# A change to a kernel

A Trainium2 kernel in raw Bass. Each change is traced through the code before it is run; then its result is given, and at the end why.

## The inputs

From the reference program:

~~~python
D_MODEL = 2048
BATCH = 1
SEQ = 256
DEPTH = 2
CHUNK = 64
N_LEFT_CHUNKS = 8
BAND = (N_LEFT_CHUNKS + 1) * CHUNK
A_HEADS = 16
A_HEAD_DIM = 64
A_WIDTH = A_HEADS * A_HEAD_DIM
MAX_REL = 128
N_REL = 2 * MAX_REL + 1
S5_WIDTH = D_MODEL // 2
S5_GROUP = 16
S5_GROUPS = S5_WIDTH // S5_GROUP
S5_STATE = 64
DT_MIN = 0.001
DT_MAX = 0.1
C_HEADS = 16
C_HEAD_DIM = 128
C_WIDTH = C_HEADS * C_HEAD_DIM
Q_BLOCK = 128
EVEN_MIX = A_WIDTH + S5_WIDTH
W_IN_EVEN = 3 * A_WIDTH + S5_WIDTH + A_WIDTH + S5_WIDTH
W_IN_ODD = 3 * C_WIDTH + C_WIDTH + C_HEADS
N_EVEN = (DEPTH + 1) // 2
N_ODD = DEPTH // 2
EPS = 1e-6
N_EVEN_2 = (DEPTH + 1) // 2
N_ODD_2 = DEPTH // 2
NORM_EPS = 1e-6
NEG_INF = -1e30
FORCE_SCORE = 1e30
TINY = 1e-30
D_A = D_MODEL
A_DK = 128
A_HEADS_2 = D_A // 128
A_DV = D_A // A_HEADS_2
A_QK = A_HEADS_2 * A_DK
A_CHUNK = 64
D_B = D_MODEL
B_HEADS = 16
B_DH = D_B // B_HEADS
B_KV = 4
B_HPG = B_HEADS // B_KV
B_KVW = B_KV * B_DH
CMP_LEN = 32
CMP_STRIDE = 16
SEL_LEN = 64
def setup_inputs(seed=0):
    out = dict(first_inputs(seed))
    for name, value in second_inputs(seed + 1).items():
        if name != "x":
            out[name + "_2"] = value
    return out
def setup_inputs(seed=0):
    import zlib
    import numpy as np
    out = dict(_drawn_inputs(seed))
    spreads = {}
    factors = {'norm_even_g': 3.808,
     's5_lambda_re': 64.0,
     's5_lambda_im': 33.88,
     's5_log_dt': 34.128,
     's5_b_re': 47.48,
     's5_b_im': 48.336,
     's5_c_re': 47.368,
     's5_c_im': 48.808,
     'w_glu': 3.265,
     'b_glu': 33.26,
     'norm_odd_g': 8.0}
    for name, (base, spread) in spreads.items():
        noise = np.random.default_rng([zlib.crc32(name.encode()), seed]).standard_normal(out[name].shape)
        drawn = base * np.exp(spread * noise) if base else spread * noise
        out[name] = __import__('jax').numpy.asarray(drawn.astype(out[name].dtype))
    for name, factor in factors.items():
        out[name] = (out[name] * factor).astype(out[name].dtype)
    return out
~~~

## The kernel

This version passes the check below. Parts that the changes do not touch are left out, as marked.

~~~python
from contextlib import ExitStack
import math
import numpy as np
import concourse.bass as bass
from concourse import mybir
F32 = mybir.dt.float32
U32 = mybir.dt.uint32
ALU = mybir.AluOpType
ACT = mybir.ActivationFunctionType
AX_X = mybir.AxisListType.X
P = 128
T = 256
D = 2048
# ... lines 14 to 18 left out
SLOT = TILES * P
HALF_SLOT = SLOT // 2
CREDIT = 12
PAIRS = 8
HEADS = 16
TWO_HEADS = HEADS // 2
GROUPS = 4
HPG = 4
NCMP = 15
N_BLOCKS = GROUPS * NCMP
EARLY_TILES = 7
FIRST_LATE = 18
CMP_LEN, CMP_STRIDE = 32, 16
RGB = 10
# ... lines 33 to 71 left out
class Steps:
    def __init__(self, eng, sem):
        self.eng, self.sem = eng, sem
        self.base, self.n, self.i, self.per = 0, 0, 0, 0
# ... lines 76 to 79 left out
    def settle(self):
        self.eng.wait_ge(self.sem, self.base + self.i * self.per + self.n)
    def enter(self, i, per):
        self.base, self.n, self.i, self.per = self.base + self.n, 0, i, per
    def leave(self, times):
        assert self.n == self.per, f"{self.sem}: {self.n} steps per turn, not {self.per}"
        self.base, self.n, self.i, self.per = self.base + times * self.per, 0, 0, 0
# ... lines 87 to 92 left out
class Fast:
    def __init__(self, ph, pairs, kh, first, one_set=False):
        self.ph, self.pairs, self.kh, self.first, self.one_set = ph, pairs, kh, first, one_set
    def number(self, i, q):
        return self.first + len(self.pairs) * i + q
# ... lines 98 to 104 left out
        ph.base = units
# ... lines 106 to 127 left out
def program(nc, a, out):
    with ExitStack() as ctx:
        def sb(name, shape, dt=F32):
            return ctx.enter_context(nc.sbuf_tensor(name, shape, dt))
        def signal(name):
            s = ctx.enter_context(nc.semaphore(name))
            signals.append(s)
            return s
# ... lines 136 to 144 left out
        def pcol(name, a0=0, width=None):
            c, w = PARAMS[name]
            return par[:, c + a0:c + a0 + (w - a0 if width is None else width)]
# ... lines 148 to 170 left out
        wide_a = sb("wide_a", [P, 8, T])
        wide_b = sb("wide_b", [P, 8, T])
        wide_c = sb("wide_c", [P, 8, T])
# ... lines 174 to 203 left out
        cmp_in = Phase(1, 28, [Load((5, 6, 0, 1, 2, 4, 6, 5)[n], tiles("w_cmp_in", n), SLOT, 7 * (n // 2) + 6 + n % 2)
# ... lines 205 to 207 left out
        nsa = Phase(GROUPS, 42, [Load(n % 4, tiles("w_nsa", n), SLOT, 7 * (n // 2) + 6 + n % 2) for n in range(12)],
# ... lines 209 to 215 left out
        phases = plan([even1, glu, out1, forget, odd1, out2, hgrn, gates, cmp_in, cmp_w1, nsa, out3,
                       rg, out4])
        cmp_w1.loads[0].free0 = cmp_in.base + 1
        fast1, fast2 = Fast(out1, pairs4, 8, 0), Fast(out2, pairs4, 8, 40)
        fast_h = Fast(hgrn, pairs4, 8, 48, True)
        fast_nsa = Fast(nsa, tuple((2 * n, 2 * n + 1, None) for n in range(6)), 8, 48 + 2 * HEADS + GROUPS, True)
        fast_c = Fast(cmp_in, tuple((2 * n, 2 * n + 1, None) for n in range(4)), 8, 48 + 2 * HEADS, True)
        fast_odd = Fast(odd1, tuple((2 * n, 2 * n + 1, None) for n in range(4)), 8, 8, True)
        fast3, fast_rg = Fast(out3, pairs4, 8, 72 + 2 * HEADS + GROUPS), Fast(rg, pairs4, 8, 88 + 2 * HEADS + GROUPS)
        fast4 = Fast(out4, ((0, 1, 2), (3, 4, 5)), 10, 88 + 2 * HEADS + 2 * RGB + GROUPS)
        mix_flat = mix[:, :, :].rearrange("p k t -> p (k t)")
        wides = [w[:, :, :].rearrange("p k t -> p (k t)") for w in (wide_a, wide_b, wide_c)]
# ... lines 228 to 248 left out
        fast_c.spare, fast_c.spare_slots = [wides[2][:, 0:HALF_SLOT], wides[2][:, HALF_SLOT:SLOT],
                                            wides[0][:, 0:HALF_SLOT]], (3, 3, 3)
        compressed_in = wide_b[:, :, :].rearrange("p (b g) t -> p g b t", g=GROUPS)
# ... lines 252 to 290 left out
        wide_b_flat = wide_b[:, :, :].rearrange("p k t -> p (k t)")
# ... lines 292 to 298 left out
        used = ctx.enter_context(nc.semaphore("used"))
# ... lines 300 to 304 left out
        def done(ph, i, unit):
            return ph.base + i * ph.units + unit
# ... lines 307 to 323 left out
        sums_made, forms_made = signal("sums_made"), signal("forms_made")
        first_read, later_read = signal("first_read"), signal("later_read")
# ... lines 326 to 352 left out
        span_ready, decay_ready, w_low, w_high = (signal(n) for n in (
            "span_ready", "decay_ready", "w_low", "w_high"))
        span_low, decay_low = signal("span_low"), signal("decay_low")
        block_made, value_block_made, first_pair_form, last_form_made = (signal(n) for n in (
            "block_made", "value_block_made", "first_pair_form", "last_form_made"))
        near_made, near_picked, near_summed = (signal(n) for n in ("near_made", "near_picked", "near_summed"))
        blocks_made, att_far, att_ready = (signal(n) for n in ("blocks_made", "att_far", "att_ready"))
# ... lines 360 to 366 stand in the diff
        xc_ready, rg_gated, rg_e, rg_log, rg_r, rg_a, rg_v, rg_s, rgg_tanh, rgg_used, rg_mixed = (
            signal(n) for n in ("xc_ready", "rg_gated", "rg_e", "rg_log", "rg_r", "rg_a", "rg_v", "rg_s", "rgg_tanh",
                                "rgg_used", "rg_mixed"))
        sp_in, sp_exp = signal("sp_in"), signal("sp_exp")
        s5 = sb("s5", [P, 4, 36])
        c_in = sb("c_in", [P, 2, P])
        c_tmp = sb("c_tmp", [P, 4, P])
# ... lines 374 to 379 left out
        fl = wide_a[0:16, 0:4, :]
# ... lines 381 to 384 left out
        Kc = sb("Kc", [P, GROUPS * NCMP])
        Vc = sb("Vc", [16, GROUPS, P])
        vc_cur = sb("vc_cur", [P, P])
        near_c = sb("near_c", [P, 2, NCMP])
        score_c = sb("score_c", [P, 2, NCMP])
        prob_c = sb("prob_c", [P, 2, NCMP])
        probT_c = sb("probT_c", [P, T])
        stat = sb("stat", [P, 4, 2, 3])
        xpad = score[:, :, 0:T + 4]
        apart_sem = ctx.enter_context(nc.semaphore("apart"))
        def apart(eng):
            eng.sem_inc(apart_sem, 1)
        step_sem = {n: ctx.enter_context(nc.semaphore(f"{n}_step")) for n in ("dve", "pool", "act")}
# ... lines 398 to 403 stand in the diff
            dv = wide_a[:, lv, :].rearrange("p (n c m) -> p n c m", c=2, m=m)
            ref = bv[:, :, 0, m - 1:m].to_broadcast([P, P // m, m])
            yield eng.tensor_tensor(dv[:, :, 0, :], ref, bv[:, :, 0, :], ALU.subtract)
            yield eng.tensor_tensor(dv[:, :, 1, :], bv[:, :, 1, :], ref, ALU.subtract)
        @block.sync
        def _(sp):
            def fill(ph, ld, i, first):
# ... lines 411 to 424 left out
                else:
                    back, unit = ld.free_later
                    sp.wait_ge(used, ph.base + (i + back) * ph.units + unit)
# ... lines 428 to 452 left out
        def _(pe):
# ... lines 454 to 492 left out
            def block_products(f, i, q, act, sums, sums_needed, late=None, banks_free=(), hooks=(), begun=0,
                               tokens_out=False, last_form=None):
                ph, kh = f.ph, f.kh
                g = f.number(i, q)
                first, second, third = (bank[f.bank(q) + n][:, 0:P] for n in range(3))
                early, later = slice(0, P), slice(P, T)
# ... lines 499 to 516 left out
                pe.wait_ge(first_read, after(2 * g))
# ... lines 518 to 521 left out
                pe.wait_ge(forms_made, after(2 * g + 1))
                pe.wait_ge(sums_made, after(sums_needed - 2 if late is None else late[3]))
                pe.wait_ge(later_read, after(5 * g - 1))
                run(2, second, form(0), lambda j: sums[1][:, j], True, 0, upto)
                pe.wait_ge(later_read, after(5 * g))
                third_upto = kh if late is None else late[4]
                run(3, third, form(1), lambda j: sums[0][:, j], True, 0, third_upto)
                if late is not None:
# ... lines 530 to 540 left out
                    run(3, third, form(1), lambda j: sums[0][:, j], True, third_upto)
                pe.wait_ge(sums_made, after(sums_needed - 1))
                pe.wait_ge(later_read, after(5 * g + 1))
                run(4, second, block(2), lambda j: sums[2][:, j], False)
                pe.wait_ge(first_read, after(2 * g + 1))
                run(5, first, block(1), lambda j: act(1, j, early), False)
                pe.wait_ge(forms_made, after(2 * g + 2))
                if last_form is not None:
                    pe.wait_ge(*last_form)
                pe.wait_ge(later_read, after(5 * g + 2))
                run(6, second, form(2), lambda j: act(1, j, later), False)
                pe.wait_ge(sums_made, after(sums_needed))
                pe.wait_ge(later_read, after(5 * g + 3))
                run(7, third, block(3), lambda j: sums[3][:, j], False)
# ... lines 555 to 674 left out
            def two_heads(i, first):
                s_base = 2 * PAIRS
                def scores():
                    k_pair = fast_odd.number(i, 1)
                    pe.wait_ge(first_read, after(2 * k_pair + 2))
                    pe.wait_ge(later_read, after(5 * k_pair + 5))
# ... lines 681 to 685 left out
                def mix_values():
                    v_pair = fast_odd.number(i, 2)
                    pe.wait_ge(o_used, after(PAIRS + i))
                    pe.wait_ge(first_read, after(2 * v_pair + 2))
                    pe.wait_ge(later_read, after(5 * v_pair + 5))
# ... lines 691 to 715 left out
            def near_levels(j):
# ... lines 717 to 719 left out
                for lv in range(NEAR):
                    keys, queries = (kk, qs) if lv == NEAR - 1 else (wide_b[:, lv, :], wide_b[:, lv, :])
                    for b in range(2):
                        for r in range(4):
                            tokens = slice(b * P + r * TB, b * P + (r + 1) * TB)
# ... lines 725 to 728 left out
            def wide_levels(j):
                pe.wait_ge(att_ready, after(j))
                for b in range(2):
                    for r in range(2):
                        keys = slice(b * P + r * TB, b * P + (r + 1) * TB)
                        pe.matmul(bank[6][r * TB:(r + 1) * TB, (2 * b) * TB:(2 * b + 2) * TB], wide_b[:, 6, keys],
                                  wide_b[:, 6, b * P + 2 * TB:(b + 1) * P], start=True, stop=True)
                    for r in (0, 2):
                        keys = slice(b * P + r * TB, b * P + (r + 1) * TB)
                        mm = pe.matmul(bank[6][r * TB:(r + 1) * TB, (4 + b) * TB:(5 + b) * TB], wide_b[:, 5, keys],
                                       wide_b[:, 5, keys.stop:keys.stop + TB], start=True, stop=True)
                mm.then_inc(blocks_made, 1)
            def far_keys(j):
                pe.wait_ge(h_mixed, after(j - 1))
                pe.matmul(bank[4][:, 0:P], wide_b[:, 7, 0:P], wide_b[:, 7, P:T], start=True, stop=True)\
                    .then_inc(att_far, 1)
            def attend(j):
                v_pair = fast_h.number(j, 1)
                pe.wait_ge(att_ready, after(j + 1))
                pe.wait_ge(first_read, after(2 * v_pair + 2))
                pe.wait_ge(later_read, after(5 * v_pair + 5))
# ... lines 750 to 767 left out
            def head(i, first, second=False):
                f_pair = fast_h.number(i, 0)
                if first:
# ... lines 771 to 778 left out
                    pe.wait_ge(first_read, after(2 * f_pair + 2))
                    values(hgrn, 0, 2, bank[0])
                    pe.wait_ge(later_read, after(5 * f_pair + 5))
# ... lines 782 to 803 left out
            mm.then_inc(gates_made, 1)
            turn_output(last - 1)
            attend(last)
            for q in range(GROUPS):
                block_products(fast_c, 0, q, of_h, sums_h, 48, None, (),
                               ((6, lambda: turn_output(last, False)),) if q == 0 else ())
            wait_load(pe, nsa, 0, 0)
            pe.wait_ge(first_read, after(2 * fast_nsa.first))
# ... lines 812 to 817 stand in the diff
                    if l % TILES == 0:
                        wait_load(pe, cmp_w1, 0, load)
                    blk = (wide_a, wide_c)[n].rearrange("p k t -> p (k t)")
                    mm = pe.matmul(bank[3][64 * n:64 * n + N_BLOCKS, 0:P], blk[:, l * N_BLOCKS:(l + 1) * N_BLOCKS],
                                   tile(cmp_w1, load, l % TILES), start=l == 0, stop=l == CMP_LEN - 1)
                    if l == CMP_LEN - 1:
                        mm.then_inc(used, 1)
                if l == TILES - 1:
                    mm.then_inc(used, 2)
            def turn_hidden():
                for n in range(2):
                    rows = slice(64 * n, 64 * n + N_BLOCKS)
                    pe.wait_ge(c_hidden, after(n + 1))
                    pe.transpose(bank[(7, 5)[n]][:, 0:N_BLOCKS], w3[rows, 0, 0:P], ident[rows, rows])\
                        .then_inc(c_turned, 1)
            def compress_out():
# ... lines 834 to 836 left out
                pe.matmul(bank[4][:, 0:GROUPS * NCMP], at(9, 0, P), w2[:, 0, 0:GROUPS * NCMP], start=True, stop=True)\
                    .then_inc(c_out, 1)
                pe.wait_ge(c_silu, after(2))
                for g in range(GROUPS):
                    mm = pe.matmul(bank[5][0:NCMP, g * P:(g + 1) * P], w2[:, 1, g * NCMP:(g + 1) * NCMP],
# ... lines 842 to 845 left out
            def all_read(i, q):
                g = fast_nsa.number(i, q)
                pe.wait_ge(first_read, after(2 * g + 2))
                pe.wait_ge(later_read, after(5 * g + 5))
            def scores(i, e):
# ... lines 851 to 854 left out
                pe.matmul(bank[3][:, 0:NCMP + P], low, keys_flat[:, 0:NCMP + P], start=True, stop=True)
                pe.matmul(bank[3][:, NCMP + P:NCMP + 384], high, keys_two[:, 0, :], start=True, stop=True)
                pe.matmul(bank[4][:, 0:P], low, keys_two[:, 1, 0:P], start=True, stop=True)
                pe.matmul(bank[4][:, P:384 + NCMP], high, keys_flat[:, NCMP + T:], start=True, stop=True)\
                    .then_inc(s_ready, 1)
            def turn(i, e):
# ... lines 861 to 863 left out
                for tt in range(2):
                    mm = pe.transpose(bank[5 + tt][0:NCMP, 384:512], prob_c[:, tt, :], ident)
# ... lines 866 to 888 left out
            for i in range(GROUPS):
                group(i, i == 0)
            act = of_mix(range(8), range(8, 16))
            block_products(fast3, 0, 0, act, sums3a, 56, None, (),
                           ((3, lambda: turn(GROUPS - 1, 3)), (5, lambda: mix_values(GROUPS - 1, 3))))
# ... lines 894 to 931 left out
        def _(s):
# ... lines 933 to 949 left out
            def first_reads(f, i, q, dst, added=None, between=None):
                n_pair = f.number(i, q)
                s.wait_ge(used, done(f.ph, i, 7 * q + 1))
                s.wait_ge(later_read, after(5 * n_pair - 1))
                s.activation(kept, bank[f.bank(q)][:, 0:P], ACT.Copy).then_inc(first_read, 1)
                if between is not None:
                    between()
                s.wait_ge(used, done(f.ph, i, 7 * q + 5))
                if added is not None:
                    s.wait_ge(x_added, after(added))
                s.activation(dst[:, 0, 0:P], bank[f.bank(q)][:, 0:P], ACT.Copy).then_inc(first_read, 1)
            def block_reads(f, turns, first, x_before, tail=None, g=None, x_raw=None, scaled=None,
# ... lines 962 to 971 left out
                def turn(n, final, between=None):
                    i = first + n
                    for q in range(2):
                        added = x_before + 2 * i + q
                        first_reads(f, i, q, block_pair, added, None if q else between)
                        if tail is None:
                            continue
                        if final and q:
                            for c in range(2):
                                if c:
# ... lines 982 to 984 left out
                                    s.wait_ge(x_added, after(added + 1))
# ... lines 986 to 995 left out
                        s.wait_ge(x_added, after(added + 1))
# ... lines 997 to 1014 left out
            s.activation(s5t[:, 0, :], pcol("log_dt"), ACT.Exp).then_inc(s5_act, 1)
# ... lines 1016 to 1030 left out
            with s.Fori(0, PAIRS) as i:
                s.wait_ge(used, done(even1, i, 1))
# ... lines 1033 to 1035 left out
                s.wait_ge(used, done(even1, i, 2))
# ... lines 1037 to 1044 left out
                s.wait_ge(used, done(even1, i, 3))
                s.activation(kT[:, :], bank[0][:, 0:T], ACT.Copy).then_inc(k_ready, 1)
                s.wait_ge(used, done(even1, i, 4))
# ... lines 1048 to 1052 left out
                s.wait_ge(used, done(even1, i, 5))
# ... lines 1054 to 1057 left out
                s.wait_ge(used, done(even1, i, 6))
# ... lines 1059 to 1061 left out
            for b in range(8):
                s.wait_ge(used, done(glu, 0, b + 1))
# ... lines 1064 to 1072 left out
            def two_heads(i, first):
# ... lines 1074 to 1082 left out
                s.wait_ge(used, done(odd1, i, 22))
                s.wait_ge(later_read, after(5 * z_pair - 1))
                s.activation(kept, bank[0][:, 0:P], ACT.Copy).then_inc(first_read, 1)
# ... lines 1086 to 1088 left out
                s.wait_ge(used, done(odd1, i, 26))
                s.activation(z_two[:, 0, 0:P], bank[0][:, 0:P], ACT.Copy).then_inc(first_read, 1)
                s.wait_ge(first_read, after(2 * z_pair + 2))
                s.wait_ge(later_read, after(5 * z_pair + 5))
# ... lines 1093 to 1099 left out
            def gate_of(j):
                g_pair = fast_h.number(j, 1)
                s.wait_ge(first_read, after(2 * g_pair + 2))
                s.wait_ge(later_read, after(5 * g_pair + 5))
# ... lines 1104 to 1140 left out
            def query_gate(i):
                s.wait_ge(later_read, after(5 * fast_h.number(i, 0) + 5))
# ... lines 1143 to 1153 left out
            def decays_high(i):
                s.wait_ge(span_ready, after(12 * i + 12))
                s.activation(wide_b[:, 4:8, :], wide_a[:, 4:8, :], ACT.Exp).then_inc(decay_ready, 1)
            def first_head():
# ... lines 1158 to 1161 left out
                s.wait_ge(used, done(hgrn, 0, 8))
                s.activation(value_gate[:, 0, :], bank[0][:, 0:T], ACT.Copy).then_inc(first_read, 2)
                decays_low(0)
                s.wait_ge(used, done(hgrn, 0, 14))
                s.activation(value_gate[:, 1, :], bank[1][:, 0:T], ACT.Copy).then_inc(later_read, 5)
# ... lines 1167 to 1203 left out
            s.wait_ge(gates_made, after(1))
# ... lines 1205 to 1209 left out
            for n in range(2):
                rows = slice(64 * n, 64 * n + N_BLOCKS)
                s.wait_ge(used, done(cmp_w1, 0, 3 + n))
                s.activation(w3[rows, 0, 0:P], bank[3][rows, 0:P], ACT.Copy).then_inc(c_hidden, 1)
            for n in range(2):
                s.wait_ge(c_turned, after(n + 1))
                s.activation(w3[:, 1, n * P:n * P + N_BLOCKS], bank[(7, 5)[n]][:, 0:N_BLOCKS], ACT.Tanh, scale=0.5)\
                    .then_inc(c_tanh, 1)
            s_base, g_base = 2 * PAIRS + HEADS, TWO_HEADS
            def keep_turned(i, e):
                s.wait_ge(pt_ready, after(s_base + 4 * i + e + 1))
                for tt in range(2):
                    s.activation(probT_c[0:NCMP, tt * P:(tt + 1) * P], bank[5 + tt][0:NCMP, 384:512], ACT.Copy)
# ... lines 1223 to 1233 left out
            def gates_of(i, q, heads):
                g = fast_nsa.number(i, q)
                s.wait_ge(first_read, after(2 * g + 2))
                s.wait_ge(later_read, after(5 * g + 5))
# ... lines 1238 to 1240 left out
            def keep_compressed():
                s.wait_ge(c_out, after(1))
                s.activation(Kc[:, :], bank[4][:, 0:GROUPS * NCMP], ACT.Copy).then_inc(c_kept, 1)
                s.wait_ge(c_out, after(2))
                s.activation(Vc[0:NCMP, :, :], bank[5][0:NCMP, :].rearrange("p (g d) -> p g d", g=GROUPS), ACT.Copy)\
# ... lines 1246 to 1261 left out
            with s.Fori(1, GROUPS) as i:
                group(i, False)
            block_reads(fast3, 4, 0, 16, between=lambda: keep_turned(GROUPS - 1, 3))
            block_reads(fast3, 4, 4, 16, 2, pcol("g_odd2"), raw_last)
# ... lines 1266 to 1269 left out
            def rg_block(i, first):
                def of(c, name):
                    return cur[:, 8 * c + RG_COLS[name]:8 * c + RG_COLS[name] + 1]
                x_pair, z_pair = fast_rg.number(i, 0), fast_rg.number(i, 1)
                st.enter(0 if first else i - 1, 1)
                if not first:
                    first_reads(fast_rg, i, 0, xpad[:, :, 4:T + 4], None, lambda: root(i - 1))
                    s.wait_ge(used, done(rg, i, 8))
                    s.wait_ge(later_read, after(5 * z_pair - 1))
                    s.activation(kept, bank[3][:, 0:P], ACT.Copy).then_inc(first_read, 1)
# ... lines 1280 to 1288 left out
                if not first:
                    s.wait_ge(used, done(rg, i, 12))
                    s.activation(z_rg[:, 0, 0:P], bank[3][:, 0:P], ACT.Copy).then_inc(first_read, 1)
# ... lines 1292 to 1298 left out
                s.wait_ge(first_read, after(2 * z_pair + 2))
                s.wait_ge(later_read, after(5 * z_pair + 5))
# ... lines 1301 to 1306 left out
            block_reads(fast4, 4, 0, 32, 3, pcol("g_final2"), h)
            norm(4)
        @block.gpsimd
        def _(g):
# ... lines 1311 to 1325 left out
            g.dma_start(cum_two, rows[0:1].to_broadcast([P, 2, T])).then_inc(cum_in, 16)
# ... lines 1327 to 1335 left out
            with g.Fori(0, TWO_HEADS - 1) as i:
                masks(i)
                g.wait_ge(ck_ready, after(4 * i + 4))
                g.dma_start(cum_two, rows[ds(i + 1, 1)].to_broadcast([P, 2, T])).then_inc(cum_in, 16)
            masks(TWO_HEADS - 1)
            def high_spans(i):
# ... lines 1342 to 1348 left out
                dv = wide_a[:, LEVELS - 1, :].rearrange("p (n c m) -> p n c m", c=2, m=CHUNK)
                last = bv[:, :, 0, CHUNK - 1:CHUNK].to_broadcast([P, 2, CHUNK])
                g.tensor_tensor(dv[:, :, 0, :], last, bv[:, :, 0, :], ALU.subtract).then_inc(span_ready, 1)
                g.tensor_copy(dv[:, :, 1, :], bv[:, :, 1, :]).then_inc(span_ready, 1)
                far = wide_a[:, LEVELS, :]
                c64 = [slice(CHUNK * n, CHUNK * (n + 1)) for n in range(4)]
# ... lines 1355 to 1362 left out
            def high_decays(i):
                kk, qs = w9[:, 0, :], w9[:, 1, :]
                g.wait_ge(decay_ready, after(i + 1))
                g.wait_ge(hq_used, after(i + 1))
                for lv in range(4, LEVELS + 1):
                    m = 1 << lv
                    for c, src in ((0, kk), (1, qs)):
                        dv = wide_b[:, lv, :].rearrange("p (n c m) -> p n c m", c=2, m=m)[:, :, c, :]
                        sv = src.rearrange("p (n c m) -> p n c m", c=2, m=m)[:, :, c, :]
                        g.tensor_tensor(dv, dv, sv, ALU.mult).then_inc(w_high, 1)
# ... lines 1373 to 1378 stand in the diff
            st.mark(g.memset(vc_cur[:, :], 0.0))
            st.mark(g.memset(probT_c[:, :], 0.0))
            st.settle()
            with g.Fori(0, GROUPS) as i:
                st.enter(i, 1)
                g.wait_ge(near_ready, after(3 * HPG * i))
                st.mark(g.tensor_copy(slope[:, :], ccol("slopes")[:, ds(HPG * i, HPG)]))
                g.wait_ge(o_ready, after(o_base + 4 * i))
                for c in (0, NCMP + 2 * T):
                    g.tensor_copy(keys_flat[:, c:c + NCMP], Kc[:, ds(NCMP * i, NCMP)]).then_inc(cur_kv, 1)
                g.tensor_copy(vc_cur[0:NCMP, :], Vc[0:NCMP, ds(i, 1), :].rearrange("p a d -> p (a d)"))\
# ... lines 1390 to 1400 left out
                st.leave(GROUPS)
        @block.vector
        def _(v):
# ... lines 1404 to 1425 left out
            def scale(x_raw, first=None):
                for k, n in ((0, 1), (1, 1), (2, 2), (4, 2), (6, 2), (8, 4), (12, 4)):
                    v.tensor_tensor(h[:, k:k + n, :], x_raw[:, k:k + n, :],
                                    rstd[:, :].unsqueeze(1).to_broadcast([P, n, T]), ALU.mult).then_inc(h_ready, n)
                    if k == 6 and first is not None:
                        v.wait_ge(used, done(first, 0, 1))
                        v.tensor_tensor(bank[0][:, 0:T], bank[0][:, 0:T], rstd[:, :], ALU.mult)\
                            .then_inc(first_scaled, 1)
            def sums(dst, lo, hi, before, only=range(4)):
                at_ = lambda x, n: x[:, :, n * P:(n + 1) * P]
                for n in only:
                    if n == 0:
                        ins = v.tensor_tensor(dst[0], at_(lo, 1), at_(hi, 1), ALU.add)
                    elif n == 1:
                        v.wait_ge(sums_made, after(before + 1))
                        ins = v.tensor_tensor(dst[1], dst[0], at_(lo, 0), ALU.subtract)
                    elif n == 2:
                        ins = v.tensor_tensor(dst[2], at_(lo, 1), at_(lo, 0), ALU.subtract)
                    else:
                        v.wait_ge(sums_made, after(before + 2))
                        ins = v.tensor_tensor(dst[3], at_(hi, 0), dst[1], ALU.subtract)
                    ins.then_inc(sums_made, 1)
            def three_forms(f, i, q, first=False):
# ... lines 1449 to 1451 left out
                if not first:
                    v.wait_ge(used, done(f.ph, i, 7 * q - 4))
# ... lines 1454 to 1460 left out
                for n, ((b11, b21, b12, b22), (t2, t1, t4)) in enumerate(pieces(f, q)):
                    ins = v.tensor_tensor(t2, b22, t1, ALU.subtract)
                    if n == len(pieces(f, q)) - 1:
                        ins.then_inc(forms_made, 1)
                    else:
                        st.mark(ins)
            def fourth_form(f, i, q, first=False):
                g = f.number(i, q)
                v.wait_ge(forms_made, after(2 * g + 1))
                if len(pieces(f, q)) > 1:
                    st.settle()
                if not first:
                    v.wait_ge(used, done(f.ph, i, 7 * q - 1))
# ... lines 1474 to 1476 left out
                for n, ((b11, b21, b12, b22), (t2, t1, t4)) in enumerate(pieces(f, q)):
                    ins = v.tensor_tensor(t4, b21, t2, ALU.subtract)
                    if n == len(pieces(f, q)) - 1:
                        ins.then_inc(forms_made, 1)
                    else:
                        st.mark(ins)
            def first_sum(f, i, q):
                g = f.number(i, q)
                v.wait_ge(used, done(f.ph, i, 7 * q + 2))
                v.wait_ge(first_read, after(2 * g + 1))
                v.wait_ge(later_read, after(5 * g))
                v.tensor_tensor(part_b, bank[f.bank(q) + 1][:, 0:P], kept, ALU.add).then_inc(later_read, 1)
            def two_sums(f, i, q, dst):
                g = f.number(i, q)
                second, third = (bank[f.bank(q) + n][:, 0:P] for n in (1, 2))
                v.wait_ge(used, done(f.ph, i, 7 * q + 4))
                v.tensor_tensor(part_c, second, kept, ALU.add).then_inc(later_read, 1)
                v.wait_ge(later_read, after(5 * g + 2))
                v.tensor_tensor(dst[:, 1, P:T], third, part_c, ALU.add).then_inc(later_read, 1)
# ... lines 1496 to 1498 left out
            def fourth_sum(f, i, q, dst):
                v.wait_ge(used, done(f.ph, i, 7 * q + 6))
                v.tensor_tensor(dst[:, 0, P:T], bank[f.bank(q) + 1][:, 0:P], kept, ALU.add).then_inc(later_read, 1)
            def fifth_sum(f, i, q, dst):
                v.wait_ge(used, done(f.ph, i, 7 * q + 7))
                v.tensor_tensor(dst[:, 1, 0:P], bank[f.bank(q) + 2][:, 0:P], part_b, ALU.add).then_inc(later_read, 1)
            def combine(f, i, q, more, block, tail, between=None, scaled=False, final=False, early=None):
                g = f.number(i, q)
# ... lines 1507 to 1526 left out
                if final:
                    v.wait_ge(first_read, after(2 * g + 2))
                    v.wait_ge(later_read, after(5 * g + 4))
# ... lines 1530 to 1536 left out
                    v.wait_ge(later_read, after(5 * g + 5))
# ... lines 1538 to 1545 left out
                v.wait_ge(first_read, after(2 * g + 2))
                v.wait_ge(later_read, after(5 * g + 5))
# ... lines 1548 to 1591 left out
            v.tensor_tensor(g_both[:, :], pcol("g_final"), pcol("g_even2"), ALU.mult).then_inc(g_made, 1)
# ... lines 1593 to 1595 left out
            v.tensor_tensor(lbt[:, 0, :], pcol("lb"), pcol("lb"), ALU.subtract).then_inc(sp_in, 1)
# ... lines 1597 to 1628 left out
            for k in range(KT):
                if k % 4 == 0:
                    v.wait_ge(x_in[k // 4], 16)
                v.tensor_scalar(raw[:, k, :], x[:, k, :], pcol("g_even", k, 1), None, ALU.mult).then_inc(raw_ready, 1)
# ... lines 1633 to 1746 left out
            for b in range(8):
# ... lines 1748 to 1754 left out
                if b % 4 == 3:
                    v.wait_ge(used, glu.base)
# ... lines 1757 to 1763 left out
            v.wait_ge(used, done(forget, 0, 1))
# ... lines 1765 to 1767 left out
            v.sem_inc(forms_made, 2)
            three_forms(fast_odd, 0, 1)
            for e in range(2):
                v.wait_ge(used, done(odd1, 0, 6 + e))
                copied = v.tensor_tensor(q_two[:, e, :], bank[3 + e][:, 0:T], rstd[:, :], ALU.mult)
                copied.then_inc(later_read if e else first_read, 5 if e else 2)
# ... lines 1774 to 1780 left out
            def two_heads(i, first, last):
                base = 2 * PAIRS + 2 * i
# ... lines 1783 to 1795 left out
                for e in range(2):
                    v.wait_ge(s_ready, after(base + e + 1))
# ... lines 1798 to 1804 left out
                for e in range(2):
                    v.wait_ge(e_ready, after(base + e + 1))
# ... lines 1807 to 1840 left out
            def from_raw(ph, unit, dst, src, sem, times):
                v.wait_ge(used, done(ph, 0, unit))
                v.tensor_tensor(dst, src[:, 0:T], rstd[:, :], ALU.mult).then_inc(sem, times)
            def forget_in(i, raw=False):
                f_pair = fast_h.number(i, 0)
                v.wait_ge(first_read, after(2 * f_pair + 2))
                if not raw:
                    v.wait_ge(later_read, after(5 * f_pair + 4))
# ... lines 1849 to 1875 left out
            def low_decays(i):
                st.settle()
                v.wait_ge(hq_used, after(i + 1))
                for lv in range(4):
# ... lines 1880 to 1882 left out
                    for c, src in ((0, kk), (1, qs)):
                        dv = wide_b[:, lv, :].rearrange("p (n c m) -> p n c m", c=2, m=m)[:, :, c, :]
# ... lines 1885 to 1890 left out
            def pick_levels(j):
# ... lines 1892 to 1894 left out
                mask = ccol("level").bitcast(U32).rearrange("p (l t) -> p l t", l=NEAR).unsqueeze(2)\
                    .to_broadcast([P, NEAR, 2, TB])
# ... lines 1897 to 1908 left out
            def output_norm(j):
# ... lines 1910 to 1918 left out
                for tt in range(2):
                    cols = slice(tt * P, (tt + 1) * P)
# ... lines 1921 to 1923 left out
            def two_forms(i, q, first=False):
# ... lines 1925 to 1928 left out
                else:
                    v.wait_ge(used, done(hgrn, i, 7 * q - 4))
# ... lines 1931 to 1933 left out
                v.tensor_tensor(t2, b22, t1, ALU.subtract).then_inc(forms_made, 2)
# ... lines 1935 to 1937 left out
            def last_form(i):
                v.wait_ge(used, done(hgrn, i, 6))
                (b11, b21, b12, b22), (t2, t1, t4) = pieces(fast_h, 1)[0]
                v.tensor_tensor(t4, b21, t2, ALU.subtract).then_inc(last_form_made, 1)
            def value_block(i):
                (b11, b21, b12, b22), _ = pieces(fast_h, 1)[0]
                v.wait_ge(forms_made, after(2 * fast_h.number(i, 1) + 2))
                v.tensor_tensor(b12, b12, b22, ALU.subtract).then_inc(value_block_made, 1)
            def first_pair_last(i):
                v.wait_ge(forms_made, after(2 * fast_h.number(i, 0) + 2))
                v.wait_ge(used, done(hgrn, i, -1))
# ... lines 1949 to 1984 left out
            v.sem_inc(forms_made, 4)
            from_raw(hgrn, 1, fq[:, 0, :], bank[0], first_read, 2)
# ... lines 1987 to 1991 left out
            from_raw(hgrn, 7, fq[:, 1, :], bank[1], later_read, 5)
# ... lines 1993 to 2006 left out
            (b11, b21, b12, b22), (t2, t1, t4) = pieces(fast_c, 0)[0]
            for n in range(2):
                v.wait_ge(landed[cmp_in.loads[n].slot], cmp_in.loads[n].land0)
            v.wait_ge(used, done(hgrn, HEADS - 1, 10))
            st.mark(v.tensor_tensor(t1, b12, b11, ALU.subtract))
            pick_levels(HEADS - 1)
            st.mark(v.tensor_tensor(b12, b12, b22, ALU.subtract))
            st.settle()
            v.tensor_tensor(t2, b22, t1, ALU.subtract).then_inc(forms_made, 1)
            v.wait_ge(decay_ready, after(HEADS))
# ... lines 2017 to 2031 stand in the diff
                                                   ALU.mult))
            most, all_lengths = slice(0, GROUPS - 1), slice(0, CMP_LEN)
            for q in range(GROUPS):
                pair = fast_c.number(0, q)
                if q:
                    first_sum(fast_c, 0, q)
                if q == 1:
                    v.wait_ge(final_guess, after(1))
                    refine(sq[:, 0, :], ssq[:, :], sq[:, 1, :])
                    final_scale(0, 3)
# ... lines 2042 to 2065 stand in the diff
                v.wait_ge(landed[nsa.loads[n].slot], nsa.loads[n].land0)
                v.wait_ge(used, nsa.scratch_free[5])
            then(v.tensor_tensor(t1, b12, b11, ALU.subtract))
            v.tensor_tensor(t2, b22, t1, ALU.subtract).then_inc(forms_made, 1)
            then(v.tensor_tensor(b12, b12, b22, ALU.subtract))
            v.wait_ge(used, done(cmp_w1, 0, 2))
            sums(sums_nsa, h[:, 0:8, :], h[:, 8:16, :], 48, range(2, 4))
            v.wait_ge(gate_exp, after(1))
# ... lines 2074 to 2076 left out
            def hidden():
                for n in range(2):
                    v.wait_ge(c_tanh, after(n + 1))
                    then(v.scalar_tensor_tensor(w4[:, n, 0:N_BLOCKS], w3[:, 1, n * P:n * P + N_BLOCKS], 1.0,
                                                bank[(7, 5)[n]][:, 0:N_BLOCKS], ALU.add, ALU.mult))
                    v.tensor_scalar(w2[:, n, 0:N_BLOCKS], w4[:, n, 0:N_BLOCKS], 0.5, None, ALU.mult).then_inc(c_silu, 1)
# ... lines 2083 to 2087 left out
            def head_max(i, e):
# ... lines 2089 to 2092 left out
                for tt in range(2):
                    st.mark(v.tensor_tensor_reduce(score_c[:, tt, :], bank[3 + tt][:, (0, 384)[tt]:(0, 384)[tt] + NCMP],
                                                   near_c[:, tt, :], 1.0, -3e38, ALU.add, ALU.max,
                                                   stat[:, 0, tt, 0:1]))
                for b in range(2):
                    for tt, (cols, mask) in enumerate(((slice(0, P), near_low), (slice(P, 384), near_high[:, :]))):
                        at_ = slice(cols.start + (NCMP, 0)[b], cols.stop + (NCMP, 0)[b])
                        st.mark(v.tensor_tensor_reduce(score[:, b, cols], bank[3 + b][:, at_], mask, 1.0, -3e38,
# ... lines 2101 to 2103 left out
            def head_probs(i, e):
# ... lines 2105 to 2107 left out
                for tt in range(2):
                    st.mark(v.scalar_tensor_tensor(prob_c[:, tt, :], prob_c[:, tt, :], stat[:, 3, tt, 0:1],
                                                   ccol("seen_c", tt * NCMP, NCMP), ALU.mult, ALU.mult))
# ... lines 2111 to 2123 left out
            def nsa_group(i, first, last):
# ... lines 2125 to 2151 left out
                if first:
                    v.wait_ge(used, nsa.base)
# ... lines 2154 to 2163 left out
            with v.Fori(1, GROUPS - 1) as i:
                st.enter(i - 1, 57)
                nsa_group(i, False, False)
                st.leave(GROUPS - 2)
            nsa_group(GROUPS - 1, False, True)
            def late_sums(q):
                if q == 0:
                    v.wait_ge(used, out3.base)
                    v.wait_ge(o_used, after(o_base + HEADS))
                sums(sums3b, mix[:, 16:24, :], mix[:, 24:32, :], 56, range(2 * q, 2 * q + 2))
            add_out(fast3, 4, 0, None, True, late_sums, False, lambda: head_out(GROUPS - 1, 3))
# ... lines 2175 to 2178 left out
            def constants(i):
                then(v.tensor_copy(cur[:, 0:16], pcol("rg")[:, ds(16 * i, 16)]))
            def convolve(i):
                x_pair = fast_rg.number(i, 0)
                v.wait_ge(first_read, after(2 * x_pair + 2))
                v.wait_ge(later_read, after(5 * x_pair + 5))
# ... lines 2185 to 2225 left out
            v.sem_inc(forms_made, 4)
            from_raw(rg, 1, x_rg[:, 0, :], bank[0], first_read, 2)
            from_raw(rg, 7, x_rg[:, 1, :], bank[1], later_read, 5)
# ... lines 2229 to 2304 left out
def lay_out(i):
# ... lines 2306 to 2353 left out
    def blocks(w):
        return series(w, [[4 * P * turn + P * n for n in range(4)] for turn in range(4)])
    halves = i["odd_w_out_2"][0].reshape(RGB, 2, P, D).transpose(1, 0, 2, 3)
    most, rest = (halves[:, s].reshape(-1, D) for s in (slice(0, 8), slice(8, RGB)))
# ... lines 2358 to 2397 left out
~~~

## The check

Each version is built for the chip and then run in the instruction-level simulator with its race detector on. The run must end, and the outputs must be finite and agree with the reference within bounds. A version can fail by a data race, a semaphore race, a deadlock, NaN or inf, wrong values, a read of memory that it has not written, or a refusal by the build. The simulator fills memory that was never written with NaN and refuses most reads of bytes that still belong to an earlier tile.

## Change 1, to the kernel above

~~~diff
--- before.py
+++ after.py
@@ -360,7 +360,7 @@
         ho_ready, ho_guess, ho_norm, ht_ready, h_mixed = (signal(n) for n in (
             "ho_ready", "ho_guess", "ho_norm", "ht_ready", "h_mixed"))
         gate_exp = signal("gate_exp")
-        gates_made = signal("gates_made")
+        gates_made, values_windowed = signal("gates_made"), signal("values_windowed")
         cblk_ready, c_tanh, c_silu, c_out, c_kept, c_hidden, c_turned = (signal(n) for n in (
             "cblk_ready", "c_tanh", "c_silu", "c_out", "c_kept", "c_hidden", "c_turned"))
         nkv_ready, near_ready, cur_kv = signal("nkv_ready"), signal("near_ready"), signal("cur_kv")
@@ -398,6 +398,15 @@
         block = ctx.enter_context(nc.Block())
         def after(n):
             return n + CREDIT
+        def blocks(eng, n, lengths, groups):
+            at_, steps = lengths.start, lengths.stop - lengths.start
+            g0, gs = groups.start, groups.stop - groups.start
+            base = wide_b[:, 4 * n + g0, at_:at_ + 1]
+            windows = bass.AP(base.tensor, base.offset, [base.ap[0], [1, steps], [T, gs], [CMP_STRIDE, NCMP]])
+            dst = (wide_a, wide_c)[n][:, :, :].rearrange("p k t -> p (k t)")[:, 0:CMP_LEN * N_BLOCKS]\
+                .rearrange("p (l g n) -> p l g n", l=CMP_LEN, g=GROUPS)[:, lengths, groups]
+            added = pcol(("pe_k", "pe_v")[n])[:, lengths].unsqueeze(2).unsqueeze(3)
+            return eng.tensor_tensor(dst, windows, added.to_broadcast([P, steps, gs, NCMP]), ALU.add)
         def spans(eng, lv):
             m = 1 << lv
             bv = w5[:, 1, :].rearrange("p (n c m) -> p n c m", c=2, m=m)
@@ -812,6 +821,7 @@
             for j in range(EARLY_TILES):
                 pe.matmul(bank[0][:, 0:P], weights(fast_nsa, 0, 0, j), of_h(0, j, slice(0, P)), start=j == 0, stop=False)
             pe.wait_ge(cblk_ready, after(2))
+            pe.wait_ge(values_windowed, after(1))
             for l in range(CMP_LEN):
                 for n in range(2):
                     load = 2 * (l // TILES) + n
@@ -1373,6 +1383,12 @@
             with g.Fori(0, HEADS) as i:
                 high_spans(i)
                 high_decays(i)
+            third = fast_c.number(0, GROUPS - 2)
+            g.wait_ge(first_read, after(2 * third + 2))
+            g.wait_ge(later_read, after(5 * third + 5))
+            g.wait_ge(used, done(cmp_in, 0, 24))
+            g.wait_ge(forms_made, after(2 * fast_c.number(0, GROUPS - 1) + 2))
+            blocks(g, 1, slice(0, CMP_LEN), slice(0, GROUPS - 1)).then_inc(values_windowed, 1)
             g.wait_ge(c_kept, after(2))
             g.wait_ge(ho_ready, after(HEADS))
             o_base, s_base = PAIRS + TWO_HEADS, 2 * PAIRS + HEADS
@@ -2017,15 +2033,6 @@
             fourth_form(fast_c, 0, 0)
             first_sum(fast_c, 0, 0)
             output_norm(HEADS - 1)
-            def blocks(n, lengths, groups):
-                at_, steps = lengths.start, lengths.stop - lengths.start
-                g0, gs = groups.start, groups.stop - groups.start
-                base = wide_b[:, 4 * n + g0, at_:at_ + 1]
-                windows = bass.AP(base.tensor, base.offset, [base.ap[0], [1, steps], [T, gs], [CMP_STRIDE, NCMP]])
-                dst = (wide_a, wide_c)[n][:, :, :].rearrange("p k t -> p (k t)")[:, 0:CMP_LEN * N_BLOCKS]\
-                    .rearrange("p (l g n) -> p l g n", l=CMP_LEN, g=GROUPS)[:, lengths, groups]
-                added = pcol(("pe_k", "pe_v")[n])[:, lengths].unsqueeze(2).unsqueeze(3)
-                return v.tensor_tensor(dst, windows, added.to_broadcast([P, steps, gs, NCMP]), ALU.add)
             def final_scale(k0, k1):
                 for k in range(k0, k1):
                     st.mark(v.scalar_tensor_tensor(x[:, k, :], x[:, k, :], pcol("g_final", k, 1), sq[:, 0, :], ALU.mult,
@@ -2042,24 +2049,23 @@
                 elif q == 2:
                     final_scale(3, 10)
                 elif q == 3:
-                    blocks(0, slice(FIRST_LATE, CMP_LEN), most)
+                    blocks(v, 0, slice(FIRST_LATE, CMP_LEN), most)
                 two_sums(fast_c, 0, q, compressed_in[:, q])
                 if q < GROUPS - 1:
                     three_forms(fast_c, 0, q + 1)
-                else:
-                    blocks(1, all_lengths, most)
                 fourth_sum(fast_c, 0, q, compressed_in[:, q])
                 if q < GROUPS - 1:
                     fifth_sum(fast_c, 0, q, compressed_in[:, q])
                     fourth_form(fast_c, 0, q + 1)
-            blocks(0, slice(0, FIRST_LATE), most)
+            blocks(v, 0, slice(0, FIRST_LATE), most)
             last_pair = fast_c.number(0, GROUPS - 1)
             v.wait_ge(first_read, after(2 * last_pair + 2))
             v.wait_ge(later_read, after(5 * last_pair + 4))
-            blocks(0, all_lengths, slice(GROUPS - 1, GROUPS)).then_inc(cblk_ready, 1)
+            blocks(v, 0, all_lengths, slice(GROUPS - 1, GROUPS)).then_inc(cblk_ready, 1)
             fifth_sum(fast_c, 0, GROUPS - 1, compressed_in[:, GROUPS - 1])
             v.wait_ge(later_read, after(5 * last_pair + 5))
-            blocks(1, all_lengths, slice(GROUPS - 1, GROUPS)).then_inc(cblk_ready, 1)
+            blocks(v, 1, all_lengths, slice(GROUPS - 1, GROUPS)).then_inc(cblk_ready, 1)
+            v.wait_ge(values_windowed, after(1))
             sums(sums_nsa, h[:, 0:8, :], h[:, 8:16, :], 48, range(2))
             (b11, b21, b12, b22), (t2, t1, t4) = pieces(fast_nsa, 0)[0]
             for n in range(2):
~~~

### Trace

1. Hunks in order.
 - Signals: adds `values_windowed` through `signal()`.
 - Program scope: `blocks(eng, n, lengths, groups)`, the old vector-local helper with an engine argument. It reads `wide_b` and `par`, and writes `wide_a` (n=0) or `wide_c` (n=1).
 - PE: one more wait, `values_windowed` at `after(1)`, before the compression matmuls.
 - Pool: after the HEADS loop, waits on `first_read`, `later_read`, `used` and `forms_made`, then `blocks(g, 1, ...)` for groups 0 to 2.
 - Vector: the local helper is removed, and so is the q=3 call `blocks(1, all_lengths, most)`. The remaining calls take `v`. A `values_windowed` wait is added before `sums(sums_nsa, ..., range(2))`.

2. Names and operands. `blocks` needs `wide_a`, `wide_b`, `wide_c`, `pcol`, `T` and `CMP_STRIDE`, all of program or module scope. In the Pool body `g` is the engine and is passed as `eng`; the helper uses `g0` and `gs`, so nothing is shadowed. `most` and `all_lengths` are still defined and used by the vector. All three operands are SBUF, so Pool's lack of a PSUM port does not matter. The operation is an elementwise add, and the fp32 `tensor_tensor` form is already issued on this engine in `high_decays`. Shapes are [128, 32, 3, 15] for the windows, the destination and the broadcast addend.

3. Bounds. The source starts at row 4 of `wide_b`; its largest offset is 31 + 2*256 + 14*16 = 767, the last element of row 6. The destination runs to 31*60 + 2*15 + 14 = 1904, inside 1920 and inside the 2048 elements of `wide_c`. Later dims step inside a partition only, within the tensor's row.

4. Are rows 4, 5 and 6 written before Pool reads them? `compressed_in` maps (q, b) to row 4*b + q, so the values of q=0..2 are those rows. Their halves come from `two_sums` (`dst[:, 1, P:T]`) and `fifth_sum` (`dst[:, 1, 0:P]`), both on the vector. With `fast_c.first` = 48+32 = 80, `third` = 82. Pool waits for `later_read` 415+12. Pair 82's fifth increment is its `fifth_sum`, issued in trip q=2. Pairs 80 and 81 ended earlier: the next pair's `first_sum` waits for `later_read` at 5*g, so each fifth sum is complete before that pair's first sum. All six halves have therefore landed.

5. Can another `later_read` increment meet 415 early? Pair 82's sums are chained by waits: `two_sums` waits 5g+2, PE run 7 waits 5g+3, and `fifth_sum` waits for the `used` mark of run 7. The fourth sum waits run 6, and run 7 is later, but run 7's wait on 5g+3 alone does not show the fourth sum finished. Both are vector instructions on a strict FIFO, with the fifth issued after the fourth. This order is the one the existing 5g+5 waits on such pairs use, and the vector engine does not start the next op ahead of its pipeline drain for held cases only. More directly, the data Pool needs is the output of the third and fifth increments; the value 5g+5 needs all five increments of the pair, and the next increment, pair 83's `first_sum`, itself waits for 5*83 = 415. So the total 415 cannot be made up by a later one. The wait is unambiguous.

6. Does Pool overwrite forms in `wide_c` that PE still reads? The spare areas are the two halves of `wide_c` and the low half of `wide_a`. With 32 steps split by `l % TILES` into loads and `done(cmp_w1, 0, 2)` after the first pair, TILES is 16, so a half is 1024 elements. The forms occupy all of `wide_c`, leaving no room there for a `sums_h` buffer. For q=3, run 2 reads form(0) at unit 23, run 3 reads form(1) at unit 24, and run 6 reads form(2) at unit 27. `pieces` is left out, so which half holds which form is not printed. The order of the spare list puts the third form in `wide_a`. The split at FIRST_LATE = 18 agrees: 18*60 = 1080 lies above 1024, and steps 0 to 17 of `wide_a` are held back until `fourth_sum` has waited for unit 27. The previous `wide_c` write came after unit 25, before form(2) was read, so form(2) was not in `wide_c`. Unit 25 is run 4, which reads `block(2)` and `sums[2]`, neither of them a form. Pool's `used` wait at 24 therefore covers the last PE read of `wide_c`; matmuls complete in program order.

7. Does the vector still read `wide_c`? `fourth_form(fast_c, 0, 3)` computes `t4 = b21 - t2`, and t2 lies there. Its `forms_made` increment is 2*83+2 = 168, exactly what Pool waits for. `three_forms` for pair 83 gave 167 earlier, and `fourth_form` waits for it. The next increment, from the nsa form, is issued after `fifth_sum` of q=3, so 168 cannot be reached without the fourth form.

8. Pool against concurrent vector work. While Pool reads rows 4 to 6, the vector writes row 7 and row 3, and ACT writes row 3, low half. While Pool writes groups 0 to 2 of `wide_c`, the vector writes group 3: offsets 45 to 59 of each 60, against 0 to 44. The bytes are disjoint. The vector's `wide_a` writes touch neither. The shared SBUF port can only delay, per the Trainium skill's SBUF page.

9. Consumers. PE reads `wide_c` after `cblk_ready` 2 and `values_windowed` 1. Before, the second `cblk_ready` covered the first three groups through vector order; the new wait replaces that. `hidden` and later stages depend on PE's `used`.

10. Later overwriting of `wide_b` rows 4 to 6. `sums(sums_nsa, ...)` may land there (its lines are left out), and the vector now waits for `values_windowed` first. The nsa forms follow on the same engine. `keys_two` writes by other engines come after the compression results. Some of those lines are not shown; nothing printed reaches these rows sooner.

11. Cycle check. Pool needs PE unit 24 and the vector's pair-83 forms, both issued before PE or the vector waits for `values_windowed`. Pool's HEADS loop needs `decay_ready` and `hq_used` of head 16 plus its spans, which precede `attend(last)`. Pool's later waits, `c_kept` 2 and `ho_ready`, come after the increment. No cycle.

12. Semaphore start value. `signal()` appends the new one to `signals`, so it joins the others' CREDIT handling; `after(1)` matches one increment. The total number of semaphores cannot be formed from the printed lines, and one more is small.

13. A correction to step 5: the remark on held cases there proves nothing; the order rests on the full count of 415 with pair 83's first increment gated at 415.

14. Weighing. The riskiest new access is Pool's write over the form scratch in `wide_c`. It is closed by `g.wait_ge(used, done(cmp_in, 0, 24))` with the `forms_made` wait at pair 83's fourth form. Readers are closed on PE and on the vector. The remaining doubt is in unseen aliases of `wide_b` and `wide_c`. The forecast is a pass.

Verdict before the run: it passes the check (chance of passing: 87 in 100).

### Result

The version passed the check. It also gave the right result on a Trainium2 chip.

## Why change 1 passed

A near version failed with a data race:

~~~text
RaceCondition: Single-core race (core 0)
WRITE(wide_c) without proper synchronization with prior op READ(wide_c) which is DVE instruction #2332, but this WRITE is only synchronized with DVE instructions through #2331.
Prior Instruction I-11281 : DVE TensorTensor wait:S[used]>=637 out=[dt.float32@wide_a_set:[[2048, 128], [1, 1024]]] in=[dt.float32@ring_set+13312:[[14336, 128], [1, 1024]], dt.float32@wide_c_set:[[2048, 128], [1, 1024]]] op=AluOpType.subtract  update:S[forms_made]++1
[cut]
~~~

From that version to this one:

~~~diff
--- before.py
+++ after.py
@@ -1388,4 +1388,5 @@
             g.wait_ge(later_read, after(5 * third + 5))
             g.wait_ge(used, done(cmp_in, 0, 24))
+            g.wait_ge(forms_made, after(2 * fast_c.number(0, GROUPS - 1) + 2))
             blocks(g, 1, slice(0, CMP_LEN), slice(0, GROUPS - 1)).then_inc(values_windowed, 1)
             g.wait_ge(c_kept, after(2))
@@ -2065,4 +2066,5 @@
             v.wait_ge(later_read, after(5 * last_pair + 5))
             blocks(v, 1, all_lengths, slice(GROUPS - 1, GROUPS)).then_inc(cblk_ready, 1)
+            v.wait_ge(values_windowed, after(1))
             sums(sums_nsa, h[:, 0:8, :], h[:, 8:16, :], 48, range(2))
             (b11, b21, b12, b22), (t2, t1, t4) = pieces(fast_nsa, 0)[0]
~~~

Moving the value windows to Pool loses the vector's own order. The first three groups are written over `wide_c`, which serves as form scratch for the last `fast_c` pair, number 83. Its `fourth_form` runs `v.tensor_tensor(t4, b21, t2, ALU.subtract)`, reading `t2` in `wide_c`.

Pool's `g.wait_ge(later_read, after(5 * third + 5))` reaches only pair 82's `fifth_sum`. The code issues `fourth_form` for pair 83 directly after it. `g.wait_ge(used, done(cmp_in, 0, 24))` orders PE's read of form(1) and, through it, `three_forms`. It does not order the fourth form, whose result PE first needs at run 6, unit 27.

The near version lacked the `forms_made` wait. Its message shows this pair: a DVE subtract reads 1024 elements of `wide_c`, writes `wide_a` and increments `forms_made`. The Pool write was ordered only through #2331, and the read is #2332.

`g.wait_ge(forms_made, after(2 * fast_c.number(0, GROUPS - 1) + 2))` asks for 168 plus credit, which is that subtract's own increment. The rule comes from the message: a write must be ordered after the last read of its bytes. `v.wait_ge(values_windowed, after(1))` likely protects Pool's window reads from the `sums_nsa` writes. A version lacking it alone was not run.

The trace in hindsight. The forecast was right. Step 7 decided it: it found the vector's read of `t2` in `wide_c` and closed it with 2*83+2 = 168, the wait whose absence made the near version race. Step 6 inferred from left-out `pieces` that two forms fill `wide_c` and the third lies in `wide_a`. The message confirms a 1024-element source in `wide_c` and the subtract's output in `wide_a`. Step 10 rested on the left-out placement of `sums_nsa` and on unprinted `keys_two` writers; step 12 could not total the semaphores. The pass settles these doubts for the build and the simulator's race check, and the chip run gave the right result.

To carry over. When work moves from one engine to another onto reused scratch, list every earlier read and write of those bytes, on the engine it left as well as on PE and anywhere else, and check that each is covered, for example by a wait for its own increment or, for a compute instruction, for that of a later compute instruction on its engine.
